# A change to a kernel

A Trainium2 kernel in raw Bass. Each change is traced through the code before it is run; then its result is given, and at the end why.

## The inputs

From the reference program:

~~~python
D_MODEL = 1024
BATCH = 1
SEQ = 512
DEPTH = 2
N_EVEN = (DEPTH + 1) // 2
N_ODD = DEPTH // 2
A_HEADS = 8
HEAD_DIM = 64
A_WIDTH = A_HEADS * HEAD_DIM
ATTN_BLOCK = 128
B_WIDTH = D_MODEL // 2
B_BLOCKS = 8
B_BLOCK_DIM = B_WIDTH // B_BLOCKS
CONV_WIDTH = 4
RG_C = 8.0
IN_AB = 3 * A_WIDTH + A_HEADS + 2 * B_WIDTH
C_WIDTH = 2 * D_MODEL
C_GROUPS = 8
C_GROUP_DIM = C_WIDTH // C_GROUPS
C_CHUNK = 128
MEM_LEN = 256
X_HEADS = 4
X_HEAD_DIM = D_MODEL // X_HEADS
N_GROUPS = 4
EXPERTS_PER_GROUP = 8
N_EXPERTS = N_GROUPS * EXPERTS_PER_GROUP
TOP_K = 2
D_EXPERT = D_MODEL // 2
EPS = 1e-6
kernel_name = "hybrid_fox_rglru_gmlp_hmoe"
~~~

The reference program's inputs, by name, type and shape:

~~~text
x: float32 [1, 512, 1024]
mem: float32 [1, 256, 1024]
norm_mix: float32 [2, 1024]
norm_cross: float32 [2, 1024]
norm_mem: float32 [2, 1024]
norm_ffn: float32 [2, 1024]
ab_w_in: float32 [1, 1024, 2568]
ab_f_bias: float32 [1, 8]
ab_q_gain: float32 [1, 64]
ab_k_gain: float32 [1, 64]
ab_conv_w: float32 [1, 4, 512]
ab_conv_b: float32 [1, 512]
ab_wa: float32 [1, 8, 64, 64]
ab_ba: float32 [1, 512]
ab_wx: float32 [1, 8, 64, 64]
ab_bx: float32 [1, 512]
ab_lambda: float32 [1, 512]
ab_w_out: float32 [1, 1024, 1024]
c_w_in: float32 [1, 1024, 4096]
c_b_in: float32 [1, 4096]
c_v_gain: float32 [1, 2048]
c_w_s: float32 [1, 8, 128, 128]
c_b_s: float32 [1, 8, 128]
c_w_out: float32 [1, 2048, 1024]
x_wq: float32 [2, 1024, 1024]
x_wkv: float32 [2, 1024, 2048]
x_wo: float32 [2, 1024, 1024]
x_q_gain: float32 [2, 256]
x_k_gain: float32 [2, 256]
moe_wg: float32 [2, 1024, 4]
moe_bg: float32 [2, 4]
moe_we: float32 [2, 1024, 32]
moe_be: float32 [2, 32]
moe_w_gate: float32 [2, 32, 1024, 512]
moe_w_up: float32 [2, 32, 1024, 512]
moe_w_down: float32 [2, 32, 512, 1024]
~~~

## The kernel

This version passes the check below. Parts that the changes do not touch are left out, as marked.

~~~python
from contextlib import ExitStack
import concourse.bass as bass
from concourse import mybir
F32 = mybir.dt.float32
F32R = mybir.dt.float32r
U32 = mybir.dt.uint32
I32 = mybir.dt.int32
ACT = mybir.ActivationFunctionType
ALU = mybir.AluOpType
AX = mybir.AxisListType
P = 128
D = 1024
KD = D // P
T = 512
TM = T // P
MEM = 256
MM = MEM // P
# ... lines 18 to 23 left out
X_HEADS, X_DIM = 4, 256
# ... lines 25 to 37 left out
PAIRS = EXPERTS // 2
BATCHES = PAIRS // 2
# ... lines 40 to 48 left out
def dense_plan():
    plan, unit = {}, 0
    for layer in range(LAYERS):
        dense = ([("in", 10), ("out", 4)] if layer % 2 == 0 else [("cin", 16), ("cout", 8)])
# ... lines 53 to 58 left out
PLAN = dense_plan()
# ... lines 60 to 82 left out
def round_plan():
    names, half = [], {}
    for l in range(LAYERS):
        names += [("nmix", l, m) for m in range(TM)]
        if l % 2 == 0:
# ... lines 88 to 94 left out
            names += [("nmem", l, m) for m in range(MM)] + [("out", l, 1)]
        else:
            names += [("cin", l, c) for c in range(4)] + [("cin", l, c) for c in range(4, 8)]
            names += [("mix", l, c) for c in range(4)] + [("cout", l, 0)]
            names += [("nmem", l, m) for m in range(MM)] + [("cout", l, c) for c in range(1, 4)]
# ... lines 100 to 107 stand in the diff
    for name in names:
        half.setdefault(name, 1 - last)
        last = half[name]
        nth[name] = used[last]
# ... lines 112 to 132 left out
def program(nc, A, out):
    ctx = ExitStack()
    with ctx:
# ... lines 136 to 142 left out
        def sb(name, shape, dt=F32, over=None, skip=0):
            if over is None:
                off = at[0]
                at[0] += -(-width(shape) // 32) * 32
            else:
                off = spot[over][0] + skip
                assert skip + width(shape) <= spot[over][1], (name, over)
            spot[name] = (off, width(shape))
            return nc.alloc_sbuf_tensor_at(name, shape, dt, offset=off)
# ... lines 152 to 160 left out
        ah = sb("ah", [P, KD, T], F32R, over="acts")
        al = sb("al", [P, KD, T], F32R, over="acts", skip=16384)
# ... lines 163 to 165 left out
        ident = sb("ident", [P, P])
        before = sb("before", [P, P])
# ... lines 168 to 179 left out
        nmax = sb("nmax", [P, 32])
        rsum = sb("rsum", [P, 32])
        rinv = sb("rinv", [P, 32])
        work = sb("work", [P, 2048])
        extra = sb("extra", [P, 16384])
# ... lines 185 to 191 stand in the diff
            v = small[0:parts, lo:lo + n]
            if len(shape) == 2:
                v = v.rearrange("p (a b) -> p a b", b=shape[1])
            return v
        fbias = sm("fbias")
        convw, convb, bab, bxb, lam = sm("convw"), sm("convb"), sm("bab"), sm("bxb"), sm("lam")
        xqg, xkg, gcol, ub, vg, rbias = sm("xqg"), sm("xkg"), sm("gcol"), sm("ub"), sm("vg"), sm("rbias")
# ... lines 199 to 206 left out
        E = 1024
# ... lines 208 to 245 left out
        mh = sb("mh", [P, KD, MEM], F32R, over="extra", skip=0)
        ml = sb("ml", [P, KD, MEM], F32R, over="extra", skip=8 * E)
        xkn = sb("xkn", [P, MM, D], over="extra", skip=24 * E)
        xkT = sb("xkT", [P, KD, MEM], over="extra", skip=32 * E)
# ... lines 250 to 256 stand in the diff
        gi8 = sb("gi8", [P, TM, 8], U32, over="extra", skip=1 * E + 256)
        gif = sb("gif", [P, TM, 1], over="extra", skip=1 * E + 384)
        ge = sb("ge", [P, TM, 4], over="extra", skip=1 * E + 448)
        gee = sb("gee", [P, TM, 4], over="extra", skip=1 * E + 512)
# ... lines 261 to 295 left out
        ps = ctx.enter_context(nc.psum_tensor("ps", [P, 8, 512], F32))
        ring_full = [sem(f"ring_full{i}") for i in range(MOE_RING)]
        wh_ready, wl_ready, w_used = sem("wh_ready"), sem("wl_ready"), sem("w_used")
        acc_done = sem("acc_done")
# ... lines 300 to 311 left out
        heads_ready = sem("heads_ready")
        res_added = sem("res_added")
        out_stored = sem("out_stored")
        S = {n: sem(n) for n in (
# ... lines 316 to 322 stand in the diff
            "h_ready hT_done hT_ready yh_ready y_split mixed y_added"
        ).split()}
        over_full = [sem(f"over_full{l}") for l in range(LAYERS)]
# ... lines 326 to 335 left out
        def dense_unit(name, l, u):
            if name == "cout":
                c, half = divmod(u, 2)
# ... lines 339 to 359 left out
        def units_before(unit):
            dense = sum(min(max(unit - u, 0), n) for (name, _), (u, n) in PLAN.items() if name != "moe")
# ... lines 362 to 376 left out
        def round_done(eng, name):
            if name[0] in DENSE:
                eng.wait_ge(w_used, first_step(*name) + 8)
            else:
                eng.wait_ge(acc_done, PLAIN[name] + 1)
            return 4 * HALF[name]
        def took(name):
            return taken[HALF[name]]
        def wait_taken(eng, name):
            eng.wait_ge(taken[HALF[name]], NTH[name] + 1)
        def all_taken(eng, next_name):
            for side in range(2):
                half_taken(eng, next_name, side)
        def half_taken(eng, next_name, side):
            r = ROUND[next_name] if next_name in ROUND else len(ROUND)
            eng.wait_ge(taken[side], len([n for n in ROUND if ROUND[n] < r and HALF[n] == side]))
        def split_hi(act, pos, upto):
            for t in range(pos, upto):
# ... lines 395 to 398 left out
                act.activation(wh[:, t % STAGE, :], ring[:, unit % RING, 512 * s:512 * (s + 1)],
                               ACT.Copy).then_inc(wh_ready, 1)
            return max(pos, upto)
        def split_lo(dve, pos, upto):
            for t in range(pos, upto):
                unit, s = unit_of_step(t)
                dve.wait_ge(wh_ready, t + 1)
                dve.tensor_tensor(wl[:, t % STAGE, :], ring[:, unit % RING, 512 * s:512 * (s + 1)],
                                  wh[:, t % STAGE, :].bitcast(F32), ALU.subtract).then_inc(wl_ready, 1)
            return max(pos, upto)
        def unit_of_step(t):
            for key, t0 in STEP0.items():
                if t0 <= t < t0 + STEPS * PLAN[key][1]:
                    return PLAN[key][0] + (t - t0) // STEPS, (t - t0) % STEPS
# ... lines 413 to 424 stand in the diff
        def fox_pt(g, e, j):
            return FOX_PT[2 * (g % 2) + e][:, PT_AT[j]:PT_AT[j] + T - j * P]
        def fox_scores(u):
# ... lines 428 to 431 left out
        def _(sp):
            for m in range(TM):
                sp.dma_start(x[:, m, :], x_in[:, m, :]).then_inc(x_loaded[m], 16)
            def free_slot(unit, l):
                user = USED_BY[unit]
                if user is not None:
                    dense, moe = units_before(user + 1)
                    if dense > units_before(user)[0]:
                        sp.wait_ge(wl_ready, STEPS * dense)
# ... lines 441 to 444 left out
                elif SLOT[unit] == RING + 1:
                    sp.wait_ge(acc_done, PLAIN["nffn", l, TM - 1] + 1)
# ... lines 447 to 477 left out
        def _(pe):
            pe.wait_ge(consts_ready, 1)
            def begin(name):
                after(pe, taken[HALF[name]], NTH[name])
                return 4 * HALF[name]
            def dense(name, l, c, hi, lo, cols=512, flip=False, rows=TM, ready=None, between={}, k0=0):
# ... lines 484 to 505 left out
            def norm_T(kind, l, tiles):
                for m in tiles:
# ... lines 508 to 514 left out
                    mm.then_inc(acc_done, 1)
# ... lines 516 to 518 left out
            def thin(name, l, which):
                b = begin((name, l, 0))
                pe.wait_ge(S["small_lo"], which + 1)
                for k in range(KD):
                    for i, (w, a) in enumerate(((whs, ah), (wls, ah), (whs, al))):
# ... lines 524 to 562 stand in the diff
                    pe.wait_ge(S["negc_ready"], 1)
                    for j in range(TM):
                        mm = pe.transpose(ps[:, b, j * A_HEADS:(j + 1) * A_HEADS], negc[:, j * P:(j + 1) * P],
                                          ident[0:A_HEADS, 0:A_HEADS])
                    mm.then_inc(acc_done, 1)
                def heads_turn(name, src, n):
                    b = begin((name, l, 0))
                    pe.wait_ge(heads_ready, n)
# ... lines 571 to 573 left out
                    mm.then_inc(acc_done, 1)
                def row_of(h):
                    return identr[:, h:h + 1].to_broadcast([P, P])
                def tops(r):
                    def run():
                        b = begin(("top", l, r))
                        if r == 0:
                            wait_taken(pe, ("kT", l, 0))
                            pe.wait_ge(S["c_rows"], 1)
                        g, tiles = TOPS[r]
                        for t, i in enumerate(tiles):
                            for e in range(2):
                                d = slice(e * A_DIM, (e + 1) * A_DIM)
                                pe.matmul(ps[:, b + 2 * t + e, 0:(i + 1) * P], qTr[d, g, i * P:(i + 1) * P],
                                          kTr[d, g, 0:(i + 1) * P], start=True, stop=False)
                        for t, i in enumerate(tiles):
                            for e in range(2):
                                n = (i + 1) * P
                                pe.matmul(ps[:, b + 2 * t + e, 0:n], row_of(2 * g + e), negcr[:, 0:n], start=False, stop=False)
                                mm = pe.matmul(ps[:, b + 2 * t + e, i * P:n], identr[:, :], causal[:, :],
                                               start=False, stop=True)
                        mm.then_inc(acc_done, 1)
                    return run
                def m_turn():
# ... lines 598 to 602 left out
                    mm.then_inc(acc_done, 1)
                def scores(u):
                    g, j = FOX_UNITS[u]
                    n = T - j * P
                    if u >= 2:
                        pe.wait_ge(S["fe_done"], 2 * (u - 1))
                    for e in range(2):
                        d = slice(e * A_DIM, (e + 1) * A_DIM)
                        pe.matmul(ps[:, fox_scores(u) + e, 0:n], kT[d, g, j * P:(j + 1) * P], qT[d, g, j * P:T],
                                  start=True, stop=False)
                    for e in range(2):
                        pe.matmul(ps[:, fox_scores(u) + e, 0:n], row_of(2 * g + e), negm[:, j * P:T], start=False, stop=False)
                        mm = pe.matmul(ps[:, fox_scores(u) + e, 0:P], causal[:, :], identr[:, :], start=False, stop=True)
                    mm.then_inc(S["fs_done"], 1)
                def values(u):
                    g, j = FOX_UNITS[u]
                    pe.wait_ge(S["fe_done"], 2 * (u + 1))
                    if j == 0 and g >= 2:
                        pe.wait_ge(S["fo_copied"], g - 1)
                    for part in range(2):
                        for e in range(2):
                            h = 2 * g + e
                            mm = pe.matmul(ps[e * A_DIM:(e + 1) * A_DIM, fox_out(g) + part, j * P:T],
                                           (v0[:, j, h * A_DIM:(h + 1) * A_DIM], ones[:, 0:A_DIM])[part], fox_pt(g, e, j),
                                           start=(j == 0), stop=(j == TM - 1))
                    if j == TM - 1:
                        mm.then_inc(S["fo_done"], 1)
# ... lines 630 to 635 left out
                dense("in", l, 4, ah, al, flip=True,
                      between={2: tops(4), 3: tops(5), 4: tops(6), 5: tops(7), 7: m_turn})
                pe.wait_ge(S["xc_ready"], 1)
                for g in range(2):
# ... lines 640 to 642 left out
                    mm.then_inc(acc_done, 1)
# ... lines 644 to 652 left out
                dense("out", l, 0, ah, al, k0=4,
                      ready=lambda k: pe.wait_ge(S["rec_lo"], k + 1) if k < 4 else pe.wait_ge(S["fo_lo"], k - 3))
                pe.wait_ge(S["fo_copied"], A_PAIRS)
                norm_T("nmem", l, range(MM))
                dense("out", l, 1, ah, al, k0=4)
            def gmlp(l):
# ... lines 659 to 664 left out
                for r in range(4):
# ... lines 666 to 671 left out
                    mm.then_inc(acc_done, 1)
# ... lines 673 to 677 left out
            def cross(l):
# ... lines 679 to 682 left out
                n0 = (2 if l == 0 else 6)
                pe.wait_ge(heads_ready, n0 + 2)
                for r in range(2):
                    b = begin(("xkT", l, r))
                    for j in range(4):
                        for m in range(MM):
                            mm = pe.transpose(ps[:, b + j, m * P:(m + 1) * P],
                                              xkn[:, m, (4 * r + j) * P:(4 * r + j + 1) * P], ident[:, :])
                    mm.then_inc(acc_done, 1)
# ... lines 692 to 721 stand in the diff
                    for m in range(TM):
                        for i, a in enumerate((xnh, xnl)):
                            mm = pe.matmul(ps[:, bank, kk * 256:(kk + 1) * 256], a[:, m, k * P:(k + 1) * P],
                                           oh[:, b % 2, m, :], start=(m == 0 and i == 0), stop=(m == TM - 1 and i == 1))
# ... lines 726 to 761 left out
            def experts(l):
                u0 = PLAN["moe", l][0]
                q0, b0 = PAIRS * l, BATCHES * l
# ... lines 765 to 931 left out
        def _(act):
            pos = [0]
            links = [0]
            def link(ins):
                links[0] += 1
                ins.then_inc(achain, 1)
                act.wait_ge(achain, links[0])
            def split(key, c, between=None):
                first = first_step(*key, c)
                for s in sorted(between or {}):
                    pos[0] = split_hi(act, pos[0], first + s)
                    between[s]()
                pos[0] = split_hi(act, pos[0], first + 8)
# ... lines 945 to 947 left out
            def tile_square(src, m, throwaway):
                after(act, squares, nsq[0])
                nsq[0] += 1
                act.activation(throwaway[:, :], src[:, m, :], ACT.Square, scale=float(D) ** -0.5,
                               accum_out=mean[:, m:m + 1]).then_inc(squares, 1)
# ... lines 953 to 958 left out
            def tile_hi(name, dst, m, kts, k0=0):
                b = round_done(act, name)
                src = ps[:, b:b + -(-kts // 4), :].rearrange("p a (k n) -> p (a k) n", n=P)
                act.activation(dst[:, k0:k0 + kts, m * P:(m + 1) * P], src, ACT.Copy).then_inc(hi_ready, 1)
# ... lines 963 to 974 left out
            def head_squares(name, tiles, dim):
                b = round_done(act, name)
                for m in range(tiles):
                    after(act, sq_used, sqs[0] - 1)
                    act.activation(sq[:, sqs[0] % 2, :], ps[:, b + m, :], ACT.Square,
                                   scale=float(dim) ** -0.5).then_inc(sq_ready, 1)
                    sqs[0] += 1
            def copy_out(name, dst, tiles, func=ACT.Copy, bias=None):
                b = round_done(act, name)
                for m in tiles:
                    kw = {} if bias is None else dict(bias=bias(m))
# ... lines 986 to 1026 stand in the diff
                act.activation(thin_view(whs)[:, :, 0:A_HEADS], wsmall[:, :, 0:A_HEADS], ACT.Copy)\
                   .then_inc(S["small_hi"], 1)
                def squares0():
                    act.wait_ge(S["negc_ready"], 1)
                    head_squares(("in", l, 0), TM, A_DIM)
                def f_terms():
                    act.wait_ge(S["f_z"], 2)
                    act.activation(ef[:, :], ef[:, :], ACT.Exp).then_inc(S["f_e"], 1)
                    act.activation(spl[:, :], spl[:, :], ACT.Exp).then_inc(S["f_e"], 1)
                    act.wait_ge(S["f_e"], 2)
                    act.activation(ef[:, :], ef[:, :], ACT.Ln, bias=onecol[0:A_HEADS, :]).then_inc(S["f_ln"], 1)
                    act.activation(spl[:, :], spl[:, :], ACT.Ln, bias=onecol[:, :]).then_inc(S["f_ln"], 1)
                def c_keys():
                    b = round_done(act, ("cT", l, 0))
                    act.activation(ckey[:, :], ps[:, b, 0:TM * A_HEADS], ACT.Copy).then_inc(took(("cT", l, 0)), 1)
                def q_out():
# ... lines 1043 to 1046 left out
                    ins.then_inc(took(("qT", l, 0)), 1)
                    act.wait_ge(S["rows_clear"], 1)
                    act.activation(negcr[0:A_HEADS, :], negc[:, :], ACT.Copy).then_inc(S["c_rows"], 1)
# ... lines 1050 to 1055 left out
                act.wait_ge(S["rows_clear"], 2)
                act.activation(negm[0:A_HEADS, :], ps[0:A_HEADS, b, :], ACT.Copy).then_inc(took(("mT", l, 0)), 1)
                split_next()
                copy_out(("in", l, 4), lambda m: gbT[:, m, :], range(4), ACT.Gelu_apprx_tanh)
                for g, (dst, bias) in enumerate(((xbT, bab), (iT, bxb))):
# ... lines 1061 to 1063 left out
                    ins.then_inc(took(("rg", l, g)), 1)
                def decay(m):
                    def run():
                        act.wait_ge(S["rg_l"], m + 1)
                        if m >= 2:
                            act.wait_ge(S["rg_var"], m - 1)
                        act.activation(aT[:, m, :], xbT[:, m, :], ACT.Exp)
                        act.activation(tanhs[:, m % 2, :], xbT[:, m, :], ACT.Tanh, scale=-1.0).then_inc(S["rg_exp"], 1)
# ... lines 1072 to 1076 left out
                def exps(u):
                    g, j = FOX_UNITS[u]
                    act.wait_ge(S["fs_done"], u + 1)
                    if j == 0 and g >= 2:
                        act.wait_ge(S["fo_done"], g - 1)
                    for e in range(2):
                        h = j * A_HEADS + 2 * g + e
                        act.activation(fox_pt(g, e, j), ps[:, fox_scores(u) + e, 0:T - j * P], ACT.Exp,
                                       bias=ckey[:, h:h + 1]).then_inc(S["fe_done"], 1)
                def output_hi(g):
                    act.wait_ge(S["fo_copied"], g + 1)
                    act.activation(ah[:, g, :], ov[:, g % 2, :], ACT.Copy).then_inc(S["fo_hi"], 1)
                def rec_his():
                    act.wait_ge(S["fo_done"], A_PAIRS - 1)
                    for m in range(4):
                        act.wait_ge(S["rec_ready"], m + 1)
                        act.activation(ah[:, 4 + m, :], gbT[:, m, :], ACT.Copy).then_inc(S["rec_hi"], 1)
                between = {0: decay(0), 1: decay(1), 2: decay(2), 3: decay(3), 6: roots, 8: lambda: output_hi(0),
# ... lines 1095 to 1103 left out
            def gmlp(l):
                def v_part(c, m):
                    def run():
                        n = c * TM + m
                        act.wait_ge(S["v_pre"], n + 1)
                        link(act.activation(v1[:, m, c * 512:(c + 1) * 512], gt[:, n % 2, :], ACT.Gelu_apprx_tanh))
                        act.activation(vjunk[:, :], v1[:, m, c * 512:(c + 1) * 512], ACT.Square,
                                       accum_out=ss[:, 4 * m + c:4 * m + c + 1]).then_inc(S["v_out"], 1)
# ... lines 1112 to 1128 left out
                for kt in range(16):
                    act.wait_ge(S["gt_ready"], kt + 1)
                    act.activation(gh[:, kt, :], gt[:, kt % 2, :], ACT.Copy).then_inc(S["gt_hi"], 1)
# ... lines 1132 to 1134 left out
            def cross(l):
                split(("kv", l), 0, {3 + m: (lambda m=m: x_square(2 * l, m)) for m in range(TM)})
                split(("kv", l), 1, {4: lambda: head_squares(("kv", l, 0), MM, X_DIM)})
                split(("kv", l), 2, {4: lambda: head_squares(("kv", l, 1), MM, X_DIM)})
                split_next()
                copy_out(("kv", l, 2), lambda m: xv[:, m, 0:512], range(MM))
                for m in range(TM):
# ... lines 1142 to 1157 stand in the diff
                return act.activation(sg[:, :], ps[:, GATE, :], ACT.Silu)
            def hidden_copy():
                return act.activation(hT[:, :, :], ps[:, TURN, :].rearrange("p (k n) -> p k n", n=P), ACT.Copy)
            def results_hi():
                return act.activation(yh[:, :], ps[:, Y:Y + 2, :].rearrange("p a n -> p (a n)"), ACT.Copy)
            def experts(l):
                q0, b0 = PAIRS * l, BATCHES * l
                for m in range(TM):
                    act.activation(xnh[:, m, :], xn[:, m, :], ACT.Copy).then_inc(S["xn_hi"], 1)
                b = round_done(act, ("route", l, 0))
                act.activation(lgT[:, :], ps[0:GROUPS + EXPERTS, b, :], ACT.Copy).then_inc(took(("route", l, 0)), 1)
                act.wait_ge(S["g_sub"], l + 1)
                act.activation(gee[:, :, :], ge[:, :, :], ACT.Exp).then_inc(S["g_exp"], 1)
                act.wait_ge(S["e_sub"], l + 1)
                act.activation(ex[:, :, :], ed[:, :, :], ACT.Exp).then_inc(S["e_exp"], 1)
# ... lines 1173 to 1177 left out
                def pair(q):
# ... lines 1179 to 1182 left out
                    act.wait_ge(stage_used, STAGES * (q0 + q) + 2)
                    after(act, S["h_ready"], q0 + q)
                    silu().then_inc(S["silu_done"], 1)
                    if q == 0 and l + 1 < LAYERS:
                        act.wait_ge(S["ws_turned"], 1)
                        act.activation(wsT[:, :, :], ps[:, MIX:MIX + 2, :].rearrange("p a (g n) -> p (a g) n", n=P),
                                       ACT.Copy).then_inc(S["wsT_ready"], 1)
                    if more:
                        gathered(b + 1, 2 * (q % 2), GATHER)
                    act.wait_ge(S["hT_done"], q0 + q + 1)
                    after(act, stage_used, STAGES * (q0 + q))
                    hidden_copy().then_inc(S["hT_ready"], 1)
                    act.wait_ge(stage_used, STAGES * (q0 + q + 1))
# ... lines 1196 to 1245 left out
        def _(dve):
            pos = [0]
            links = [0]
            def link(ins):
                links[0] += 1
                ins.then_inc(chain, 1)
                dve.wait_ge(chain, links[0])
            def split(key, c, between=None):
                first = first_step(*key, c)
                for s in sorted(between or {}):
                    pos[0] = split_lo(dve, pos[0], first + s)
                    between[s]()
                pos[0] = split_lo(dve, pos[0], first + 8)
# ... lines 1259 to 1261 left out
            def scale(kind, l, m, src):
# ... lines 1263 to 1291 left out
            def tile_lo(name, hi, lo, m, kts):
# ... lines 1293 to 1296 left out
                dve.tensor_tensor(lo[:, 0:kts, m * P:(m + 1) * P], src,
                                  hi[:, 0:kts, m * P:(m + 1) * P].bitcast(F32), ALU.subtract).then_inc(took(name), 1)
# ... lines 1299 to 1307 left out
            def head_scales(name, tiles, nh, dim, dst):
# ... lines 1309 to 1315 left out
                ins.then_inc(took(name), 1)
                wait_taken(dve, name)
                dve.engine_nop().then_inc(heads_ready, 1)
            def residual(name, cols, last):
# ... lines 1320 to 1324 left out
                    if last:
                        ins.then_inc(res_added, 1)
                if last:
# ... lines 1328 to 1364 stand in the diff
                                  thin_view(whs)[:, :, 0:A_HEADS].bitcast(F32), ALU.subtract).then_inc(S["small_lo"], 1)
                dve.wait_ge(params, 64)
                dve.tensor_copy(identr[:, :], ident[:, :])
                link(dve.tensor_scalar(qg[:, :], qg[:, :], float(A_DIM) ** -0.5, None, ALU.mult))
                link(dve.tensor_scalar(xqg[:, :, :], xqg[:, :, :], float(X_DIM) ** -0.5, None, ALU.mult))
                args = (TM, A_HEADS, A_DIM)
                def f_inputs():
                    b = round_done(dve, ("f", l, 0))
                    dve.tensor_scalar(zf[:, :], ps[0:A_HEADS, b, :], fbias[:, :], None, ALU.add)\
                       .then_inc(took(("f", l, 0)), 1)
# ... lines 1375 to 1380 left out
                def f_sums():
                    dve.wait_ge(S["f_ln"], 2)
                    link(dve.tensor_tensor(zf[:, :], zf[:, :], ef[:, :], ALU.subtract))
                    dve.tensor_tensor_scan(negc[:, :], onecol[0:A_HEADS, :].to_broadcast([A_HEADS, T]), zf[:, :], 0.0,
                                           ALU.mult, ALU.subtract).then_inc(S["negc_ready"], 1)
                    link(dve.tensor_tensor(spl[:, :], lam2[:, :], spl[:, :], ALU.subtract))
                    link(dve.tensor_scalar(spl[:, :], spl[:, :], RG_C, None, ALU.mult))
                def k_out():
# ... lines 1389 to 1391 left out
                    ins.then_inc(took(("kT", l, 0)), 1)
                def maxima(r):
                    g, tiles = TOPS[r]
                    b = round_done(dve, ("top", l, r))
                    for t, i in enumerate(tiles):
                        ins = dve.tensor_reduce(nmax[:, i * A_HEADS + 2 * g:i * A_HEADS + 2 * g + 2],
                                                ps[:, b + 2 * t:b + 2 * t + 2, 0:(i + 1) * P], AX.X, ALU.max, negate=True)
                    ins.then_inc(took(("top", l, r)), 1)
# ... lines 1400 to 1461 left out
                    dve.tensor_tensor(ov[:, g % 2, :], ps[:, fox_out(g), :], osum[:, :], ALU.mult).then_inc(S["fo_copied"], 1)
                def output_lo(g):
                    dve.wait_ge(S["fo_copied"], g + 1)
                    dve.wait_ge(S["fo_hi"], g + 1)
                    dve.tensor_tensor(al[:, g, :], ov[:, g % 2, :], ah[:, g, :].bitcast(F32),
                                      ALU.subtract).then_inc(S["fo_lo"], 1)
# ... lines 1468 to 1490 left out
            def gmlp(l):
                def v_part(c, m):
                    def run():
                        n = c * TM + m
                        if n == 0:
                            dve.wait_ge(S["vbias_loaded"], 16)
                        b = round_done(dve, ("cin", l, c))
                        after(dve, S["v_out"], n - 1)
                        dve.tensor_tensor(gt[:, n % 2, :], ps[:, b + m, :], vbias[:, c * 512:(c + 1) * 512], ALU.add)\
                           .then_inc(S["v_pre"], 1)
                        if m == TM - 1:
                            dve.wait_ge(S["v_pre"], n + 1)
                            dve.engine_nop().then_inc(took(("cin", l, c)), 1)
# ... lines 1504 to 1522 left out
                dve.tensor_scalar(v1[:, 3, :], v1[:, 3, :], rx[:, 3:4], None, ALU.mult).then_inc(S["v_scaled"], 1)
# ... lines 1524 to 1526 left out
                for kt in range(16):
# ... lines 1528 to 1535 left out
                    if kt % 4 == 3:
                        dve.engine_nop().then_inc(took(name), 1)
                    dve.tensor_tensor(gt[:, kt % 2, :], gt[:, kt % 2, :], uT[:, kt, :], ALU.mult).then_inc(S["gt_ready"], 1)
# ... lines 1539 to 1542 left out
                for c in range(1, 4):
                    between = {3: lambda c=c: residual(("cout", l, c - 1), 256, False)}
# ... lines 1545 to 1549 left out
            def cross(l):
# ... lines 1551 to 1562 left out
                for r in range(2):
                    b = round_done(dve, ("xkT", l, r))
                    for j in range(4):
                        ins = dve.tensor_scalar(xkT[:, 4 * r + j, :], ps[:, b + j, 0:MEM], xkg[:, l, j % 2:j % 2 + 1],
                                                None, ALU.mult)
                    ins.then_inc(took(("xkT", l, r)), 1)
                args = (TM, 2, X_DIM)
                xqh = lambda c: lambda: head_scales(("xq", l, c), *args, lambda m: xqn[:, m, 512 * c:512 * (c + 1)])
                split(("xq", l), 0)
# ... lines 1572 to 1578 stand in the diff
            def route(l):
                dve.tensor_copy(iotac[:, :], iota[:, :])
                link(dve.memset(gpad[:, :, :], -3.0e38))
                b = round_done(dve, ("logits", l, 0))
                lv = ps[:, b, 0:TM * 64].rearrange("p (m n) -> p m n", n=64)[:, :, 0:36]
                dve.tensor_tensor(lg[:, :, :], lv, rbias[:, l, :].unsqueeze(1).to_broadcast([P, TM, 36]),
                                  ALU.add).then_inc(took(("logits", l, 0)), 1)
# ... lines 1586 to 1594 left out
                dve.tensor_tensor(ge[:, :, :], lg[:, :, 0:GROUPS], gm8[:, :, 0:1].to_broadcast([P, TM, GROUPS]),
                                  ALU.subtract).then_inc(S["g_sub"], 1)
# ... lines 1597 to 1608 left out
                dve.tensor_tensor(ed[:, :, :], em8[:, :, 1:2], em8[:, :, 0:1], ALU.subtract).then_inc(S["e_sub"], 1)
# ... lines 1610 to 1659 left out
            def experts(l):
                q0, b0 = PAIRS * l, BATCHES * l
# ... lines 1662 to 1754 left out
        def _(pool):
            links = [0]
            def link(ins):
                links[0] += 1
                ins.then_inc(pchain, 1)
                pool.wait_ge(pchain, links[0])
# ... lines 1761 to 1803 left out
            for l in range(LAYERS):
                norm_power(TM)
                if l % 2 == 0:
# ... lines 1807 to 1810 left out
                    pool.memset(negcr[:, :].bitcast(F32), 0.0).then_inc(S["rows_clear"], 1)
                    round_done(pool, ("kT", l, 0))
                    pool.memset(negm[:, :].bitcast(F32), 0.0).then_inc(S["rows_clear"], 1)
                    pool.wait_ge(S["rec_ready"], 4)
                    pool.wait_ge(S["fo_done"], A_PAIRS)
# ... lines 1816 to 1826 left out
                if l % 2:
                    for kt in range(16):
                        pool.wait_ge(S["gt_hi"], kt + 1)
                        pool.tensor_tensor(gl[:, kt, :], gt[:, kt % 2, :], gh[:, kt, :].bitcast(F32),
                                           ALU.subtract).then_inc(S["gt_lo"], 1)
                norm_power(TM)
                load_gain("ffn", l)
                power(2 * MM)
# ... lines 1835 to 1841 stand in the diff
                    .then_inc(S[f"small_loaded{l + 1}"], 16)
                norm_power(TM)
                if l + 1 < LAYERS:
                    load_gain("mix", l + 1)
# ... lines 1846 to 1890 left out
~~~

## The check

Each version is built for the chip and then run in the instruction-level simulator with its race detector on. The run must end, and the outputs must be finite and agree with the reference within bounds. A version can fail by a data race, a semaphore race, a deadlock, NaN or inf, wrong values, a read of memory that it has not written, or a refusal by the build. The simulator fills memory that was never written with NaN and refuses most reads of bytes that still belong to an earlier tile. The race detector takes semaphore waits and drains, with what follows from them, as order. Queue order serves between TensorE's matmuls and transposes, except in the row-tile case below; on another engine it does not order a compute instruction's write after an earlier compute instruction's read, whatever the distance. It also counts as data races, when nothing orders them, two engines on one PSUM bank and 32-partition quadrant, reads included; two matmuls from different row tiles of one tiling mode into one bank and quadrant; and two Pool instructions in which different Q7 cores both read or both write the same 16 partitions, the cores being counted from each operand's start partition. A wait on an engine's compute instruction covers its earlier compute instructions. Most reads of SBUF or PSUM bytes last written under another tensor's name are refused, padding included.

## Change 1, to the kernel above

~~~diff
--- before.py
+++ after.py
@@ -100,8 +100,8 @@
         names += [("kv", l, c) for c in range(3)]
         names += [("ncross", l, m) for m in range(TM)] + [("xkT", l, 0), ("xkT", l, 1)]
         names += [("xq", l, c) for c in range(2)] + [("kv", l, 3)]
-        names += [("xqT", l, c) for c in range(2)]
         names += [("xo", l, c) for c in range(2)]
+        half.update({("xq", l, 0): 0, ("xq", l, 1): 1, ("kv", l, 3): 0, ("xo", l, 0): 0, ("xo", l, 1): 1})
         names += [("nffn", l, m) for m in range(TM)] + [("route", l, 0), ("logits", l, 0), ("rank", l, 0)]
     nth, used = {}, [0, 0]
     last = 1
@@ -185,7 +185,7 @@
         small = sb("small", [P, PACKED])
         assert at[0] <= nc.sbuf_usable_end, (at[0], nc.sbuf_usable_end)
         junk = sb("junk", [P, D], over="work")
-        prob = sb("prob", [P, 2, 512], over="work")
+        prob = sb("prob", [P, 4, MEM], over="work")
         sq = sb("sq", [P, 2, 512], over="work", skip=4096)
         def sm(name):
             lo, n, parts, shape = PACK[name]
@@ -250,7 +250,7 @@
         xv = sb("xv", [P, MM, D], over="extra", skip=40 * E)
         xqT = sb("xqT", [P, KD, T], over="extra", skip=48 * E)
         xqn = sb("xqn", [P, TM, D], over="extra", skip=16 * E)
-        ptX = [sb(f"ptX{h}", [P, MM, T], over="extra", skip=(16 + 4 * h) * E) for h in range(2)]
+        ptX = [sb(f"ptX{h}", [P, MM, T], over="extra", skip=4 * h * E) for h in range(2)]
         lg = sb("lg", [P, TM, 36], over="extra", skip=0)
         gpad = sb("gpad", [P, TM, 8], over="extra", skip=1 * E)
         gm8 = sb("gm8", [P, TM, 8], over="extra", skip=1 * E + 128)
@@ -316,7 +316,7 @@
             "small_loaded0 small_loaded1 small_loaded2 small_hi small_lo "
             "f_z f_e f_ln negc_ready v_ready xb_ready sp_e sp_ln xc_ready rg_sig rg_l rg_exp rg_var "
             "rg_sqrt rec_ready rec_hi rec_lo gate_ready "
-            "rows_clear c_rows fs_done fe_done fo_done fo_copied fo_ready fo_hi fo_lo s_done mx_done p_done pn_done pt_done pt_copied o_done o_hi o_copied "
+            "rows_clear c_rows fs_done fe_done fo_done fo_copied fo_ready fo_hi fo_lo q_turned q_out s_done mx_done p_done pn_done pt_done pt_copied o_done o_hi o_copied "
             "mem_loaded v_pre v_out vbias_loaded bs_loaded v_scaled ws_loaded ws_masked ws_turned wsT_ready gt_ready gt_hi gt_lo "
             "g_sub g_exp e_sub e_exp cnt_ready tab_ready "
             "xn_hi xn_lo tabw_ready oh_ready x_gathered xg_ready sel_done selT_ready slot_w wcol_ready silu_done "
@@ -413,12 +413,8 @@
             raise AssertionError(t)
         N_STEPS = _steps
         items_x = [(h, i) for h in range(X_HEADS) for i in range(TM)]
-        SCORES, T_BANK, O_BANK = 3, 3, 5
-        SHAPE = {"x": (2, 1, 1)}
-        PT = {"x": ptX}
-        HEAD0 = {("x", 0): 0, ("x", 1): X_HEADS}
-        GROUP0 = {("x", 0): 0, ("x", 1): X_HEADS}
-        ATT0 = {("x", 0): 0, ("x", 1): len(items_x)}
+        N_ITEMS = len(items_x)
+        SCORES, SCORE_BANK, PT_BANK, Q_BANK, O_BANK = 3, (2, 0, 1), (4, 7), (2, 3, 2, 3, 3, 3, 3, 3), 5
         FOX_PT = (pt0, pt1, pt2, pt3)
         FOX_UNITS = [(g, j) for g in range(A_PAIRS) for j in range(TM)]
         TOPS = [(g, tiles) for g in range(A_PAIRS) for tiles in ((3, 0), (2, 1))]
@@ -524,39 +520,6 @@
                         mm = pe.matmul(ps[:, b, 0:T], w[:, 36 * k:36 * k + P], a[:, k, :],
                                        start=(k == 0 and i == 0), stop=(k == KD - 1 and i == 2))
                 mm.then_inc(acc_done, 1)
-            def attention(kind, l, items, nk_of, score, head_values, next_name):
-                n0, g0 = ATT0[kind, l], GROUP0[kind, l]
-                o_banks, o_buffers, heads = SHAPE[kind]
-                all_taken(pe, next_name)
-                def scores(n):
-                    if n >= SCORES:
-                        pe.wait_ge(S["p_done"], n0 + n - SCORES + 1)
-                    score(*items[n], n % SCORES).then_inc(S["s_done"], 1)
-                def transposes(n):
-                    h, i = items[n]
-                    pe.wait_ge(S["pn_done"], n0 + n + 1)
-                    if n >= 2:
-                        pe.wait_ge(S["pt_copied"], n0 + n - 1)
-                    for j in range(nk_of(i)):
-                        mm = pe.transpose(ps[:, T_BANK + n % 2, j * P:(j + 1) * P],
-                                          prob[:, n % 2, j * P:(j + 1) * P], ident[:, :])
-                    mm.then_inc(S["pt_done"], 1)
-                def values(h):
-                    g = h // heads
-                    pe.wait_ge(S["pt_copied"], n0 + TM * (h + 1))
-                    if g >= o_buffers and h % heads == 0:
-                        pe.wait_ge(S["o_copied"], g0 + g - o_buffers + 1)
-                    head_values(h, O_BANK + o_banks * (g % o_buffers), PT[kind][h % 2]).then_inc(S["o_done"], 1)
-                for n in range(SCORES - 1):
-                    scores(n)
-                for n in range(len(items)):
-                    if n + SCORES - 1 < len(items):
-                        scores(n + SCORES - 1)
-                    transposes(n)
-                    if n % TM == 0 and n:
-                        values(n // TM - 1)
-                values(len(items) // TM - 1)
-                pe.wait_ge(S["o_copied"], g0 + len(items) // TM // heads)
             def fox(l):
                 def c_turn():
                     b = begin(("cT", l, 0))
@@ -692,30 +655,69 @@
                 split_written("ncross", l, TM)
                 for c in range(2):
                     dense("xq", l, c, ah, al)
-                dense("kv", l, 3, mh, ml, rows=MM)
-                for r in range(2):
-                    b = begin(("xqT", l, r))
-                    pe.wait_ge(heads_ready, n0 + 3 + r)
-                    for j in range(4):
-                        for m in range(TM):
-                            mm = pe.transpose(ps[:, b + j, m * P:(m + 1) * P],
-                                              xqn[:, m, (4 * r + j) * P:(4 * r + j + 1) * P], ident[:, :])
-                    mm.then_inc(acc_done, 1)
-                def score(h, i, bank):
+                t0, h0, q0 = N_ITEMS * l, X_HEADS * l, KD * l
+                def turn(j):
+                    pe.wait_ge(heads_ready, n0 + 3 + j // 4)
+                    if j >= 2:
+                        pe.wait_ge(S["q_out"], q0 + (j - 1 if j < 4 else j))
+                    for m in range(TM):
+                        mm = pe.transpose(ps[:, Q_BANK[j], m * P:(m + 1) * P], xqn[:, m, j * P:(j + 1) * P], ident[:, :])
+                    mm.then_inc(S["q_turned"], 1)
+                def scores(n):
+                    h, i = items_x[n]
+                    if i == 0:
+                        pe.wait_ge(S["q_out"], q0 + max(2 * h + 2, 4))
+                    if n >= SCORES:
+                        pe.wait_ge(S["p_done"], t0 + n - SCORES + 1)
                     for kk in range(2):
-                        mm = pe.matmul(ps[:, bank, 0:MEM], xqT[:, 2 * h + kk, i * P:(i + 1) * P],
+                        mm = pe.matmul(ps[:, SCORE_BANK[n % SCORES], 0:MEM], xqT[:, 2 * h + kk, i * P:(i + 1) * P],
                                        xkT[:, 2 * h + kk, :], start=(kk == 0), stop=(kk == 1))
-                    return mm
-                def head_values(h, bank, pt):
+                    mm.then_inc(S["s_done"], 1)
+                def transposes(n):
+                    pe.wait_ge(S["pn_done"], t0 + n + 1)
+                    if n >= 2:
+                        pe.wait_ge(S["pt_copied"], t0 + n - 1)
+                    for j in range(MM):
+                        mm = pe.transpose(ps[:, PT_BANK[n % 2], j * P:(j + 1) * P], prob[:, n % 4, j * P:(j + 1) * P],
+                                          ident[:, :])
+                    mm.then_inc(S["pt_done"], 1)
+                def values(h):
+                    pe.wait_ge(S["pt_copied"], t0 + TM * (h + 1))
+                    if h:
+                        pe.wait_ge(S["o_copied"], h0 + h)
                     for half in range(2):
                         for j in range(MM):
-                            mm = pe.matmul(ps[:, bank + half, :],
-                                           xv[:, j, h * X_DIM + half * P:h * X_DIM + (half + 1) * P], pt[:, j, :],
+                            mm = pe.matmul(ps[:, O_BANK + half, :],
+                                           xv[:, j, h * X_DIM + half * P:h * X_DIM + (half + 1) * P], ptX[h % 2][:, j, :],
                                            start=(j == 0), stop=(j == MM - 1))
-                    return mm
-                attention("x", l, items_x, lambda i: MM, score, head_values, ("xo", l, 0))
-                for c in range(2):
-                    dense("xo", l, c, ah, al)
+                    mm.then_inc(S["o_done"], 1)
+                def turns(*js):
+                    def run():
+                        for j in js:
+                            turn(j)
+                    return run
+                dense("kv", l, 3, mh, ml, rows=MM, between={1: turns(0, 1), 5: turns(2, 3)})
+                scores(0)
+                half_taken(pe, ("xo", l, 0), 0)
+                for n in range(1, SCORES):
+                    scores(n)
+                half_taken(pe, ("xo", l, 0), 1)
+                for n in range(N_ITEMS):
+                    if n + SCORES < N_ITEMS:
+                        scores(n + SCORES)
+                    transposes(n)
+                    if n % 2 and n < 8:
+                        turn(4 + n // 2)
+                    if n % TM == 0 and n:
+                        values(n // TM - 1)
+                def heads_out(h):
+                    return lambda: pe.wait_ge(S["o_copied"], h0 + h + 1)
+                def first():
+                    pe.wait_ge(S["p_done"], t0 + N_ITEMS)
+                    heads_out(0)()
+                dense("xo", l, 0, ah, al, between={0: first, 1: lambda: values(X_HEADS - 1), 2: heads_out(1), 4: heads_out(2),
+                                                   6: heads_out(3)})
+                dense("xo", l, 1, ah, al)
             def gather(b, bank, block):
                 for kk in range(2):
                     k = 2 * block + kk
@@ -986,41 +988,6 @@
                     ins = act.activation(dst(m), ps[:, b + m, :], func, **kw)
                     if m == tiles[-1] and m == (MM if name[0] == "kv" else TM) - 1:
                         ins.then_inc(took(name), 1)
-            def attention(kind, l, items, nk_of, hooks):
-                n0, g0 = ATT0[kind, l], GROUP0[kind, l]
-                o_banks, o_buffers, heads = SHAPE[kind]
-                h0 = HEAD0[kind, l]
-                def exps(n):
-                    h, i = items[n]
-                    w = nk_of(i) * P
-                    act.wait_ge(S["mx_done"], n0 + n + 1)
-                    if n >= 2:
-                        act.wait_ge(S["pt_done"], n0 + n - 1)
-                    act.activation(prob[:, n % 2, 0:w], ps[:, n % SCORES, 0:w], ACT.Exp, bias=nmax[:, n:n + 1],
-                                   accum_out=rsum[:, n:n + 1]).then_inc(S["p_done"], 1)
-                def copies(n):
-                    h, i = items[n]
-                    act.wait_ge(S["pt_done"], n0 + n + 1)
-                    if h >= 2:
-                        act.wait_ge(S["o_done"], h0 + h - 1)
-                    act.activation(PT[kind][h % 2][:, 0:nk_of(i), i * P:(i + 1) * P],
-                                   ps[:, T_BANK + n % 2, 0:nk_of(i) * P].rearrange("p (j n) -> p j n", n=P),
-                                   ACT.Copy).then_inc(S["pt_copied"], 1)
-                def output_hi(g):
-                    act.wait_ge(S["o_done"], h0 + heads * (g + 1))
-                    b = O_BANK + o_banks * (g % o_buffers)
-                    act.activation(ah[:, o_banks * g:o_banks * (g + 1), :], ps[:, b:b + o_banks, :],
-                                   ACT.Copy).then_inc(S["o_hi"], 1)
-                exps(0)
-                for n in range(len(items)):
-                    if n + 1 < len(items):
-                        exps(n + 1)
-                    copies(n)
-                    if n in hooks:
-                        hooks[n]()
-                    if n % (TM * heads) == 1 and n > 1:
-                        output_hi(n // (TM * heads) - 1)
-                output_hi(len(items) // TM // heads - 1)
             def fox(l):
                 act.wait_ge(consts_ready, 2)
                 act.wait_ge(S["small_loaded0"], 16)
@@ -1142,16 +1109,50 @@
                     tile_hi(("ncross", l, m), ah, m, KD)
                 split(("xq", l), 0)
                 split(("xq", l), 1, {3: lambda: head_squares(("xq", l, 0), TM, X_DIM)})
-                split(("kv", l), 3, {3: lambda: head_squares(("xq", l, 1), TM, X_DIM)})
+                t0, h0, q0 = N_ITEMS * l, X_HEADS * l, KD * l
+                def turned(j):
+                    act.wait_ge(S["q_turned"], q0 + j + 1)
+                    act.activation(xqT[:, j, :], ps[:, Q_BANK[j], :], ACT.Copy, scale=xqg[:, l, j % 2:j % 2 + 1])\
+                       .then_inc(S["q_out"], 1)
+                def turns(*js):
+                    def run():
+                        for j in js:
+                            turned(j)
+                    return run
+                def squares_and_turns():
+                    head_squares(("xq", l, 1), TM, X_DIM)
+                    turns(0, 1)()
+                split(("kv", l), 3, {3: squares_and_turns, 7: turns(2, 3)})
                 split_next()
                 copy_out(("kv", l, 3), lambda m: xv[:, m, 512:1024], range(MM))
-                for r in range(2):
-                    b = round_done(act, ("xqT", l, r))
-                    for j in range(4):
-                        ins = act.activation(xqT[:, 4 * r + j, :], ps[:, b + j, :], ACT.Copy,
-                                             scale=xqg[:, l, j % 2:j % 2 + 1])
-                    ins.then_inc(took(("xqT", l, r)), 1)
-                attention("x", l, items_x, lambda i: MM, {})
+                def exps(n):
+                    act.wait_ge(S["mx_done"], t0 + n + 1)
+                    if n >= 4:
+                        act.wait_ge(S["pt_done"], t0 + n - 3)
+                    act.activation(prob[:, n % 4, :], ps[:, SCORE_BANK[n % SCORES], 0:MEM], ACT.Exp, bias=nmax[:, n:n + 1],
+                                   accum_out=rsum[:, n:n + 1]).then_inc(S["p_done"], 1)
+                def copies(n):
+                    h, i = items_x[n]
+                    act.wait_ge(S["pt_done"], t0 + n + 1)
+                    if h >= 2:
+                        act.wait_ge(S["o_done"], h0 + h - 1)
+                    act.activation(ptX[h % 2][:, :, i * P:(i + 1) * P],
+                                   ps[:, PT_BANK[n % 2], 0:MEM].rearrange("p (j n) -> p j n", n=P),
+                                   ACT.Copy).then_inc(S["pt_copied"], 1)
+                def output_hi(h):
+                    act.wait_ge(S["o_done"], h0 + h + 1)
+                    act.activation(ah[:, 2 * h:2 * h + 2, :], ps[:, O_BANK:O_BANK + 2, :], ACT.Copy).then_inc(S["o_hi"], 1)
+                for n in range(2):
+                    exps(n)
+                for n in range(N_ITEMS):
+                    if n + 2 < N_ITEMS:
+                        exps(n + 2)
+                    copies(n)
+                    if n % 2 and n < 8:
+                        turned(4 + n // 2)
+                    if n % TM == 1 and n > 1:
+                        output_hi(n // TM - 1)
+                output_hi(X_HEADS - 1)
                 split(("xo", l), 0)
                 split(("xo", l), 1)
             def silu():
@@ -1328,37 +1329,6 @@
                     dve.engine_nop().then_inc(took(name), 1)
                 else:
                     ins.then_inc(took(name), 1)
-            def attention(kind, l, items, nk_of, hooks):
-                n0, g0 = ATT0[kind, l], GROUP0[kind, l]
-                o_banks, o_buffers, heads = SHAPE[kind]
-                def maxima(n):
-                    w = nk_of(items[n][1]) * P
-                    dve.wait_ge(S["s_done"], n0 + n + 1)
-                    dve.tensor_reduce(nmax[:, n:n + 1], ps[:, n % SCORES, 0:w], AX.X, ALU.max, negate=True)\
-                       .then_inc(S["mx_done"], 1)
-                def normalise(n):
-                    w = nk_of(items[n][1]) * P
-                    dve.wait_ge(S["p_done"], n0 + n + 1)
-                    link(dve.reciprocal(rinv[:, n:n + 1], rsum[:, n:n + 1]))
-                    dve.tensor_scalar(prob[:, n % 2, 0:w], prob[:, n % 2, 0:w], rinv[:, n:n + 1], None,
-                                      ALU.mult).then_inc(S["pn_done"], 1)
-                def output_lo(g):
-                    dve.wait_ge(S["o_hi"], g0 + g + 1)
-                    b = O_BANK + o_banks * (g % o_buffers)
-                    k = slice(o_banks * g, o_banks * (g + 1))
-                    dve.tensor_tensor(al[:, k, :], ps[:, b:b + o_banks, :], ah[:, k, :].bitcast(F32),
-                                      ALU.subtract).then_inc(S["o_copied"], 1)
-                for n in range(SCORES - 1):
-                    maxima(n)
-                for n in range(len(items)):
-                    normalise(n)
-                    if n + SCORES - 1 < len(items):
-                        maxima(n + SCORES - 1)
-                    if n in hooks:
-                        hooks[n]()
-                    if n % (TM * heads) == 2 and n > 2:
-                        output_lo(n // (TM * heads) - 1)
-                output_lo(len(items) // TM // heads - 1)
             def fox(l):
                 dve.wait_ge(S["small_hi"], 1)
                 dve.tensor_tensor(thin_view(wls)[:, :, 0:A_HEADS], wsmall[:, :, 0:A_HEADS],
@@ -1572,7 +1542,29 @@
                 split(("xq", l), 1, {3: lambda: head_means(("xq", l, 0), *args), 5: xqh(0)})
                 split(("kv", l), 3, {3: lambda: head_means(("xq", l, 1), *args), 7: xqh(1)})
                 split_next()
-                attention("x", l, items_x, lambda i: MM, {})
+                t0, h0 = N_ITEMS * l, X_HEADS * l
+                def maxima(n):
+                    dve.wait_ge(S["s_done"], t0 + n + 1)
+                    dve.tensor_reduce(nmax[:, n:n + 1], ps[:, SCORE_BANK[n % SCORES], 0:MEM], AX.X, ALU.max, negate=True)\
+                       .then_inc(S["mx_done"], 1)
+                def normalise(n):
+                    dve.wait_ge(S["p_done"], t0 + n + 1)
+                    link(dve.reciprocal(rinv[:, n:n + 1], rsum[:, n:n + 1]))
+                    dve.tensor_scalar(prob[:, n % 4, :], prob[:, n % 4, :], rinv[:, n:n + 1], None,
+                                      ALU.mult).then_inc(S["pn_done"], 1)
+                def output_lo(h):
+                    dve.wait_ge(S["o_hi"], h0 + h + 1)
+                    dve.tensor_tensor(al[:, 2 * h:2 * h + 2, :], ps[:, O_BANK:O_BANK + 2, :],
+                                      ah[:, 2 * h:2 * h + 2, :].bitcast(F32), ALU.subtract).then_inc(S["o_copied"], 1)
+                for n in range(SCORES):
+                    maxima(n)
+                for n in range(N_ITEMS):
+                    normalise(n)
+                    if n + SCORES < N_ITEMS:
+                        maxima(n + SCORES)
+                    if n % TM == 2 and n > 2:
+                        output_lo(n // TM - 1)
+                output_lo(X_HEADS - 1)
                 split(("xo", l), 0)
                 split(("xo", l), 1, {3: lambda: residual(("xo", l, 0), 512, False)})
                 residual(("xo", l, 1), 512, True)
@@ -1835,7 +1827,7 @@
                 power(2 * MM)
                 power(2 * TM)
                 power(2 * TM)
-                pool.wait_ge(S["o_copied"], GROUP0["x", l] + X_HEADS)
+                pool.wait_ge(S["o_copied"], X_HEADS * (l + 1))
                 pool.dma_start(wsmall[:, :, 0:GROUPS], A["moe_wg"][l].rearrange("(p k) n -> p k n", p=P))\
                     .then_inc(S[f"small_loaded{l + 1}"], 16)
                 pool.dma_start(wsmall[:, :, GROUPS:36], A["moe_we"][l].rearrange("(p k) n -> p k n", p=P))\
~~~

### Trace

1. Hunks in order.
 - Round plan: drops the two `xqT` rounds and pins the halves of xq 0/1, kv 3 and xo 0/1.
 - `prob`: `[P, 2, 512]` becomes `[P, 4, MEM]`.
 - `ptX`: from (16+4h)E to 4hE in `extra`.
 - Semaphores: adds `q_turned` and `q_out`.
 - Constants: `SCORE_BANK` (2,0,1), `PT_BANK` (4,7), `Q_BANK` (2,3,2,3,3,3,3,3), `O_BANK` 5.
 - PE: `attention` removed; turns go inside kv 3, and values(3) inside xo 0.
 - ACT: `turned` inside kv 3 and the item loop; `exps` runs two ahead.
 - DVE: `maxima` runs three ahead.
 - Pool: the `o_copied` threshold is rewritten.

2. Space. `al` skips 16384 over an `ah` of 8x512 fp32, so skips are bytes.
 - `mh` holds 0 to 8E and `ml` 8E to 16E. `xqn` holds 16E to 32E, `xkT` 32E to 40E, `xv` 40E to 48E, `xqT` 48E to 64E.
 - Each `ptX` is 2x512x4 = 4096 bytes, so the pair now covers 0 to 8E, exactly `mh`.
 - `prob` is still 4096 bytes and stops where `sq` begins.

 Nothing grows.

3. Does `ptX` overwrite `mh` while kv 3 still reads it? The first write is `copies(0)`, after `act.wait_ge(S["pt_done"], t0 + n + 1)`. That increment sits on a PE transpose issued after all of `dense("kv", l, 3, mh, ml, ...)`, and PE matmuls complete in program order. The move is also needed, because `xqn` is now read until turn 7, well after `copies(0)`. Afterwards `lg` and `gpad` land on `ptX[0]`. The DVE writes them in `route`, after `output_lo(3)`, which follows `o_hi`, which follows `o_done` of values(3). Ordered.

4. Banks in kv 3. It has half 0 and `rows=MM`, hence banks 0 and 1. Turns 0 and 1 write banks 2 and 3, last held by xq 0, also half 0. The turn waits `heads_ready` n0+3, raised after xq 0 was taken. Turn 2 (bank 2) waits `q_out` q0+1, so turned(0) has read it; turn 3 waits q0+2. Turns 4 to 7 all use bank 3: turn 4 waits q0+4 and turn 7 waits q0+7, each the turn before it. The formula `j - 1 if j < 4 else j` is exact. A turn's `start` clears only its own bank, so kv 3's open groups survive.

5. Does the `xqn` read meet a write? Turns 0 to 3 read columns 0:512, written by xqh(0). xqh(1) writes 512:1024 in the meantime, which is disjoint. Turns 4 and up wait n0+4. The old `xkn` bytes under `xqn` are rewritten under `xqn`'s name before these reads.

6. Deadlock inside kv 3?
 - ACT splits 3 steps, does the xq 1 squares, then needs `q_turned` q0+2.
 - PE reaches its step 1 hook with only early steps, which the DVE splits before its own hook at 3.
 - ACT then splits to 7 and needs turns 2 and 3 at PE step 5. Those need `wl` steps below 7, available before the DVE's hook at 7, and `q_out` q0+2, already given.
 - The DVE's head_means needs `sq_ready`, which ACT raises before `turns(0, 1)`.

 No cycle.

7. Start of attention.
 - scores(0) goes to bank 2 after `q_out` q0+4, so turned(2) has released that bank. It may precede kv 3's copy-out, which reads only banks 0 and 1.
 - scores(1) and scores(2) use banks 0 and 1, after `half_taken(pe, ("xo", l, 0), 0)`, which counts kv 3.
 - Transposes into 4 and 7 follow the half 1 wait, which counts xq 1.

8. Middle trips.
 - At n=1 PE issues scores(4), head 1, waiting `q_out` q0+4: turns 0 to 3 are done.
 - At n=5 it issues scores(8), waiting q0+6; turns 4 and 5 came at n=1 and n=3, and ACT's turned(5) is in its trip 3. That trip needs exps(5), whose scores(5) came at PE trip 2.
 - At n=9 scores(12) waits q0+8; turn 7 came at n=7.
 - scores(n) waits `p_done` n-2, which is exps(n-3), the previous user of the bank. The DVE's read precedes it through `mx_done`.

9. `prob` slots: exps(n) waits `pt_done` n-3, so transposes(n-4) has finished with slot n%4, and normalise(n-4) lies before that. PT banks: transposes(n) waits copies(n-2). `ptX`: copies of head h wait values(h-2). Every threshold matches its producer.

10. Outputs. values(0) runs at PE n=4, output_hi(0) at ACT n=5, output_lo(0) at DVE n=6, and values(1) at PE n=8 waits `o_copied` h0+1. DVE trip 6 first needs scores(9), which PE issues at trip 6. values(2) at n=12 leads to output_lo(2) at n=14. No ring forms.

11. Tail: does xo 0 deadlock against `output_hi(X_HEADS - 1)`? ACT splits xo 0 only after output_hi(3), which needs values(3). PE runs values(3) at the step 1 hook, after step 0, so step 0's weights must exist already. `split_next()` runs on both ACT and DVE right after kv 3, ahead of attention. Its body is left out; its name and place give it at least the first xo step. values(3) itself needs `pt_copied` 16 and `o_copied` h0+3, both reached without any xo weight.

12. Banks at xo. xo 0 writes banks 0 to 3. `first` waits all `p_done`, freeing 0, 1 and 2; bank 3 was freed by `q_out` q0+8 before scores(12). values(3) uses 5 and 6, apart from the open xo groups. xo 1 writes 4 to 7: `pt_copied` 16 frees 4 and 7, and `heads_out(3)` frees 5 and 6. Activation reads: steps 0-1 need head 0, 2-3 head 1, 4-5 head 2, 6-7 head 3, matching hooks 0, 2, 4 and 6. Whether a hook runs before its step's matmuls is in left-out lines; the ACT and DVE hooks split up to s and then call, which is that form.

13. Counts and removed waits. `NTH`, `ROUND` and `half_taken` are derived from the plan, so pinned halves stay consistent; two same-half rounds in a row merely serialize on `taken`. The removed final `o_copied` wait is replaced by `heads_out(3)`. Pool's `X_HEADS * (l + 1)` equals the old 4 and 8. Any use of the deleted tables in left-out lines cannot be judged.

14. Early `xqT` writes: ACT now writes 48E to 56E during kv 3, which reads only `mh` and `ml`. `xkT` and `xv` are elsewhere. Operands are legal: Copy with a [P,1] scale from PSUM to SBUF, as the removed lines had it.

15. Weighing. No printed line leaves a race or a wrong threshold. The riskiest new access is ACT's write of `ptX` over `mh`, closed by the `pt_done` wait. The remaining doubt is the unseen `split_next` and hook order, where a hang would come first. The forecast is a pass.

Verdict before the run: it passes the check (chance of passing: 80 in 100).

### Result

The version passed the check. It also gave the right result on a Trainium2 chip.

## Why change 1 passed

A near version failed with a data race:

~~~text
RaceCondition: Single-core race (core 0)
READ(xqn_133) without proper synchronization with prior op WRITE(ptX0_134) which is Activation instruction #247, but this READ is only synchronized with Activation instructions through #245.
Prior Instruction I-11645 : ACT Activation wait:S[pt_done]>=1 out=[dt.float32@ptX0_134_set:[[1024, 128], [512, 2], [1, 128]]] in=[dt.float32@ps_set+2048:[[4096, 128], [1, 256]], 0, 1, 0] func=ActivationFunctionType.Copy  update:S[pt_copied]++1
[cut]
~~~

From that version to this one:

~~~diff
--- before.py
+++ after.py
@@ -251,5 +251,5 @@
         xqT = sb("xqT", [P, KD, T], over="extra", skip=48 * E)
         xqn = sb("xqn", [P, TM, D], over="extra", skip=16 * E)
-        ptX = [sb(f"ptX{h}", [P, MM, T], over="extra", skip=(16 + 4 * h) * E) for h in range(2)]
+        ptX = [sb(f"ptX{h}", [P, MM, T], over="extra", skip=4 * h * E) for h in range(2)]
         lg = sb("lg", [P, TM, 36], over="extra", skip=0)
         gpad = sb("gpad", [P, TM, 8], over="extra", skip=1 * E)
~~~

The change delays the last four query turns (turns 0 to 3 move earlier, into kv 3): `turn(4 + n // 2)` now runs inside the item loop, at trips 1, 3, 5 and 7. So `xqn`, at 16E to 32E of `extra`, is still being read after `copies(0)` has written `ptX[0]`. The old `ptX` at `(16 + 4 * h) * E` lay on the first two row tiles of `xqn`. The line that keeps the version right is `skip=4 * h * E`, which puts the pair at 0 to 8E, on `mh`. PE has issued the last `mh` read, in kv 3, before `transposes(0)`, and ACT writes only after `pt_done`; TensorE completes matmuls in order (the Trainium skill, TensorE page).

The near version differs only in that skip. Its message names a write of `ptX0` that waits `S[pt_done]>=1`, which is `copies(0)`, and an unordered read of `xqn`, likely the first transpose of turn 4. That turn waits `heads_ready` and `q_out` q0+4. The message says the read is ordered with Activation through #245, and the write is #247. The rule is the checker's, shown by the message; the overlap is in the code.

In the kernel before the change all `xqn` reads came before `attention`, so the shared place was safe there.

The trace in hindsight. Step 3 decided it: it asks whether `ptX` overwrites `mh`, says that the move is needed because "`xqn` is now read until turn 7", and closes the write over `mh` with `pt_done`. The recount agrees: each `ptX` is 4096 bytes, scores(12) at trip 9 waits q0+8, and the old Pool thresholds were 4 and 8. Steps 11 and 12 rested on guesses about the left-out bodies of `split_next` and `dense`, and step 13 left open the use of deleted tables. The pass settles that no hang, race or missing name came from them in the check, and the chip run gave the right result.

To carry over. When reads of a buffer are moved later, into a loop that other engines share, list every tensor laid over its bytes and check that each one's first write is ordered after the last moved read.
